# A change to a kernel

A Trainium2 kernel in Tile. Each change is traced through the code before it is run; then its result is given, and at the end why.

## The inputs

From the reference program:

~~~python
D_MODEL = 1024
BATCH = 1
SEQ = 1024
DEPTH = 1
DEC_BATCH = 1
DEC_SEQ = 64
PAST_LEN = 128
CHUNK = 64
PLE_DIM = 256
N_HEADS = 8
QK_NOPE = 64
QK_ROPE = 32
QK_DIM = QK_NOPE + QK_ROPE
V_DIM = 64
Q_LORA = 256
KV_LORA = 256
ROPE_THETA = 10000.0
ATTN_SCALE = QK_DIM ** -0.5
CONV_DIM = 512
CONV_W = 3
N_GROUPS = 4
EXPERTS_PER_GROUP = 8
N_EXPERTS = N_GROUPS * EXPERTS_PER_GROUP
TOP_K = 2
EXPERT_HIDDEN = 256
MOE_BLOCK = 128
Q_BLOCK = 128
EPS = 1e-6
IN_COLS = Q_LORA + KV_LORA + QK_ROPE + 3 * CONV_DIM + 2 * D_MODEL
kernel_name = "mla_shortconv_gated_hier_moe_stream_step"
_drawn_inputs = setup_inputs
def setup_inputs(seed: int = 0) -> dict:
    key = jax.random.key(seed)
    ks = jax.random.split(key, 32)
    L = DEPTH
    return {
        "x_prompt": _normal(ks[0], (BATCH, SEQ, D_MODEL), 1.0),
        "x_sample": _normal(ks[1], (DEC_BATCH, DEC_SEQ, D_MODEL), 1.0),
        "cache_kv_latent": _normal(ks[2], (L, DEC_BATCH, PAST_LEN, KV_LORA), 1.0),
        "cache_k_rope": _normal(ks[3], (L, DEC_BATCH, PAST_LEN, QK_ROPE), 1.0),
        "state_conv": _normal(ks[4], (L, DEC_BATCH, CONV_W - 1, CONV_DIM), 1.0),
        "p_prompt": _normal(ks[5], (L, BATCH, SEQ, PLE_DIM), 1.0),
        "p_sample": _normal(ks[6], (L, DEC_BATCH, DEC_SEQ, PLE_DIM), 1.0),
        "g_mix": _gain(ks[7], (L, D_MODEL)),
        "w_in": _normal(ks[8], (L, D_MODEL, IN_COLS), D_MODEL ** -0.5),
        "g_cq": _gain(ks[9], (L, Q_LORA)),
        "w_uq": _normal(ks[10], (L, Q_LORA, N_HEADS * QK_DIM), Q_LORA ** -0.5),
        "g_qn": _gain(ks[11], (L, QK_NOPE)),
        "g_qr": _gain(ks[12], (L, QK_ROPE)),
        "g_ckv": _gain(ks[13], (L, KV_LORA)),
        "w_ukv": _normal(ks[14], (L, KV_LORA, N_HEADS * (QK_NOPE + V_DIM)), KV_LORA ** -0.5),
        "g_kn": _gain(ks[15], (L, QK_NOPE)),
        "g_kr": _gain(ks[16], (L, QK_ROPE)),
        "w_oa": _normal(ks[17], (L, N_HEADS * V_DIM, D_MODEL), (N_HEADS * V_DIM) ** -0.5),
        "conv_w": _normal(ks[18], (L, CONV_W, CONV_DIM), CONV_W ** -0.5),
        "w_oc": _normal(ks[19], (L, CONV_DIM, D_MODEL), CONV_DIM ** -0.5),
        "w_o": _normal(ks[20], (L, D_MODEL, D_MODEL), D_MODEL ** -0.5),
        "g_ffn": _gain(ks[21], (L, D_MODEL)),
        "w_rg": _normal(ks[22], (L, D_MODEL, N_GROUPS), D_MODEL ** -0.5),
        "b_rg": _normal(ks[23], (L, N_GROUPS), 0.01),
        "w_re": _normal(ks[24], (L, D_MODEL, N_EXPERTS), D_MODEL ** -0.5),
        "b_re": _normal(ks[25], (L, N_EXPERTS), 0.01),
        "w1": _normal(ks[26], (L, N_EXPERTS, D_MODEL, EXPERT_HIDDEN), D_MODEL ** -0.5),
        "w3": _normal(ks[27], (L, N_EXPERTS, D_MODEL, EXPERT_HIDDEN), D_MODEL ** -0.5),
        "w2": _normal(ks[28], (L, N_EXPERTS, EXPERT_HIDDEN, D_MODEL), EXPERT_HIDDEN ** -0.5),
        "g_ple": _gain(ks[29], (L, D_MODEL)),
        "w_pg": _normal(ks[30], (L, D_MODEL, D_MODEL), D_MODEL ** -0.5),
        "w_ple": _normal(ks[31], (L, PLE_DIM, D_MODEL), PLE_DIM ** -0.5),
    }
def setup_inputs(seed=0):
    import zlib
    import numpy as np
    out = dict(_drawn_inputs(seed))
    spreads = {}
    factors = {'g_cq': 5.894,
     'g_qn': 7.779,
     'g_qr': 18.011,
     'g_kn': 5.203,
     'b_rg': 13.626,
     'g_ple': 7.122,
     'b_re': 3.454}
    for name, (base, spread) in spreads.items():
        noise = np.random.default_rng([zlib.crc32(name.encode()), seed]).standard_normal(out[name].shape)
        drawn = base * np.exp(spread * noise) if base else spread * noise
        out[name] = __import__('jax').numpy.asarray(drawn.astype(out[name].dtype))
    for name, factor in factors.items():
        out[name] = (out[name] * factor).astype(out[name].dtype)
    return out
~~~

## The kernel

This version passes the check below. Parts that the changes do not touch are left out, as marked.

~~~python
from contextlib import ExitStack
import concourse.bass as bass
import concourse.tile as tile
from concourse import mybir
from concourse._compat import with_exitstack
F32 = mybir.dt.float32
F32R = mybir.dt.float32r
BF16 = mybir.dt.bfloat16
I32 = mybir.dt.int32
AF = mybir.ActivationFunctionType
OP = mybir.AluOpType
AX = mybir.AxisListType
# ... lines 13 to 17 left out
D = 1024
KD = 8
# ... lines 20 to 26 left out
TN = [128] * 8 + [64]
NE = 32
CAP = 96
# ... lines 30 to 33 left out
def body(ctx, tc, a):
    nc = tc.nc
    def pool(name, bufs=1, side=None, space=None):
# ... lines 37 to 61 left out
    def split(p, raw, shape, tag, bufs, eng=None):
# ... lines 63 to 67 left out
    def rstd(out, ss, scale, n):
        nc.gpsimd.tensor_scalar(out=out, in0=ss, scalar1=scale, scalar2=EPS, op0=OP.mult, op1=OP.add)
        nc.gpsimd.tensor_tensor(out=out, in0=out, in1=mhalf[:out.shape[0], :n], op=OP.pow)
    def rstd_c(out, ss, cvec, n):
        nc.gpsimd.tensor_tensor(out=out, in0=ss, in1=cvec, op=OP.mult)
        nc.gpsimd.tensor_scalar(out=out, in0=out, scalar1=1.0, scalar2=EPS, op0=OP.mult, op1=OP.add)
# ... lines 74 to 85 left out
    x1d = dram.tile([T, D], F32, name="x1d")
    h2d = dram.tile([T, D], F32, name="h2d")
    Yd = dram.tile([A2, D], F32, name="Yd")
# ... lines 89 to 108 left out
    def g_split(g):
        wsp[g] = split(wp, wraw.pop(g), [128, KD, 128], "w", 2)
# ... lines 111 to 128 left out
    def ev_x(ct):
# ... lines 130 to 134 left out
        def f(ps, o, n):
# ... lines 136 to 138 left out
            if o + n == T:
# ... lines 140 to 144 left out
                for k in (1, 2):
                    nc.vector.scalar_tensor_tensor(out=cv, in0=u[:, k:k + UW - 2], scalar=cw[:, ct, k:k + 1], in1=cv,
                                                   op0=OP.mult, op1=OP.add)
# ... lines 148 to 159 left out
    grow = xp.tile([1, D], F32, name="grow")
# ... lines 161 to 163 left out
    xt_, hx_, rs_ = {}, {}, {}
    def A0(i):
        xt_[i] = xp.tile([128, D], F32, name="xt", bufs=3)[:TN[i]]
        nc.sync.dma_start(xt_[i], a["x"][128 * i:128 * i + TN[i]])
    def A1(i):
        junk = xp.tile([128, D], F32, name="junk")[:TN[i]]
        ss = xp.tile([128, 1], F32, name="ss", bufs=3)[:TN[i]]
        nc.scalar.activation(junk, xt_[i], AF.Square, accum_out=ss)
        rs_[i] = xp.tile([128, 1], F32, name="rs", bufs=3)[:TN[i]]
        rstd(rs_[i], ss, 1.0 / D, 1)
    hb_ = {}
    def B(i):
        hx = xp.tile([128, D], F32, name="hx", bufs=2)[:TN[i]]
        for b in range(2):
            c = slice(512 * b, 512 * b + 512)
            nc.vector.scalar_tensor_tensor(out=hx[:, c], in0=xt_[i][:, c], scalar=rs_[i], in1=gbk[b][:TN[i]],
                                           op0=OP.mult, op1=OP.mult)
        xt_.pop(i)
        hx_[i] = hx
    def Tr(i):
        hb_[i] = []
        for b in range(2):
            ps = bank()
            for j in range(4):
                k = 4 * b + j
                n = TN[i]
                nc.tensor.transpose(ps[:, 128 * j:128 * j + n], hx_[i][:, 128 * k:128 * k + 128], ident[:n, :n])
            hb_[i].append(ps)
        hx_.pop(i)
    def C(i):
        c0, n = 128 * i, TN[i]
# ... lines 195 to 232 left out
    xs_.close()
# ... lines 234 to 246 left out
    def open_gate():
        cs_.close()
# ... lines 249 to 263 left out
    def ev_y(d):
        gm = gm_t.pop(d)
# ... lines 266 to 289 left out
    def job_split(j):
# ... lines 291 to 293 left out
        if kind == "y":
            wsp["y", d] = split(gs_["p"], wraw.pop(("y", d)), [128, 4, 128], "woc", 1)
# ... lines 296 to 300 left out
    for j, (kind, d, g) in enumerate(jobs):
# ... lines 302 to 305 left out
        w = wsp.pop(("y", d) if kind == "y" else g)
# ... lines 307 to 330 left out
    gs_["s"].close()
    ws.close()
    zs.close()
# ... lines 334 to 363 left out
    def L_mm(i):
        p1, p2 = bank(), bank()
        for p, c in ((p1, slice(0, 256)), (p2, slice(256, 544))):
# ... lines 367 to 375 left out
    def fold(ps, tmp):
        nc.scalar.copy(tmp[0:64], ps[64:128])
        nc.vector.tensor_tensor(out=ps[0:64], in0=ps[0:64], in1=tmp[0:64], op=OP.add)
    def L_stat(i):
        p1, p2 = st3[i]
        ss = lp.tile([128, 3], F32, name="ss3", bufs=2)
# ... lines 382 to 386 left out
        nc.scalar.activation(cq, p1[:, 0:256], AF.Square, accum_out=ss[:, 0:1])
        nc.scalar.activation(ltk[:, 0:256], p2[:, 0:256], AF.Square, accum_out=ss[:, 1:2])
        nc.scalar.activation(ltk[:, 256:288], p2[:, 256:288], AF.Square, accum_out=ss[:, 2:3])
        rs = lp.tile([128, 3], F32, name="rs3", bufs=2)
        rstd_c(rs, ss, cnorm[:, 16:19], 3)
        st3[i] += [rs, cq, ltk]
    def L_norm(i):
        p1, p2, rs, cq, ltk = st3[i]
        c0, n = 128 * i, TN[i]
# ... lines 396 to 403 left out
        nc.vector.tensor_tensor(out=ltk[:, 272:288], in0=tk[:, 1, 0:16], in1=tk[:, 0, 16:32], op=OP.add)
# ... lines 405 to 414 left out
    def L_ev(i):
        ps, ps2 = st3.pop(i)
        c0, n = 128 * i, TN[i]
# ... lines 418 to 434 left out
    def q_a(i):
        xh, xl = cqT.pop(i)
        qn = hwp.tile([128, NH, 96], F32, name="qn")
        ss = hwp.tile([128, 16], F32, name="ssq")
        ps2 = [bank(), bank()]
        for b in range(2):
# ... lines 441 to 448 left out
            nc.scalar.activation(qn[:, 4 * b:4 * b + 4].rearrange("p h c -> p (h c)"), ps2[b][:, :384], AF.Square)
        nc.vector.tensor_reduce(out=ss[:, 0:8], in_=qn[:, :, 0:64], axis=AX.X, op=OP.add)
        nc.vector.tensor_reduce(out=ss[:, 8:16], in_=qn[:, :, 64:96], axis=AX.X, op=OP.add)
        rs = hwp.tile([128, 16], F32, name="rsq")
        rstd_c(rs, ss, cnorm[:, 0:16], 16)
        st4["q", i] = (ps2, rs, qn)
    def q_b(i):
        ps2, rs, qn = st4.pop(("q", i))
# ... lines 457 to 468 left out
        nc.vector.tensor_tensor(out=qn[:, :, 80:96], in0=tt[:, 1, :, 0:16], in1=tt[:, 0, :, 16:32], op=OP.add)
        nc.sync.dma_start(qnd[i // 4][:, :, i % 4].rearrange("q p c -> p q c"), qn.rearrange("p (q t) c -> p q (t c)", t=2))
    def kv_a(i):
        xh, xl = latT.pop(i)
# ... lines 473 to 484 left out
        nc.scalar.activation(kn.rearrange("p h c -> p (h c)"), p2[0], AF.Square)
        ss = hwp.tile([128, 8], F32, name="ssk")
        nc.vector.tensor_reduce(out=ss, in_=kn, axis=AX.X, op=OP.add)
        rs = hwp.tile([128, 8], F32, name="rsk")
        rstd(rs, ss, 1.0 / 64, 8)
# ... lines 490 to 497 left out
    def kv_b(i):
        p, rs, kn = st4.pop(("k", i))
# ... lines 500 to 521 left out
    def fg_ev(j, c):
# ... lines 523 to 525 left out
        nc.scalar.activation(g, fps.pop(j)[:, 0:n], AF.Tanh, scale=0.5)
        if j % 2:
            nc.vector.scalar_tensor_tensor(out=g, in0=g, scalar=1.0, in1=fw.pop(("y", j))[:, :n], op0=OP.add,
                                           op1=OP.mult)
        else:
            nc.vector.tensor_scalar(out=g, in0=g, scalar1=0.5, scalar2=0.5, op0=OP.mult, op1=OP.add)
# ... lines 532 to 538 left out
    def fill_n(n):
        for _ in range(n):
            if fill:
                fill.pop(0)()
# ... lines 543 to 561 left out
    for i in range(NT + 3):
# ... lines 563 to 565 left out
        if i == NT - 1:
            gs_["q"].close()
            hs.close()
# ... lines 569 to 598 left out
    psA.close()
    hws.close()
    us.close()
    lat.close()
# ... lines 603 to 645 left out
    def u_S(u):
# ... lines 647 to 652 left out
        q = slice(r0, r0 + 128)
        for c in range(nch):
            kk = slice(c0 + c * w, c0 + c * w + w)
# ... lines 656 to 663 left out
    def u_exp(u):
# ... lines 665 to 667 left out
        nc.scalar.activation(P[:, :nk].rearrange("p (c w) -> p c w", c=nch), s, AF.Exp, bias=nm, accum_out=sm)
# ... lines 669 to 675 left out
    def u_T(u):
        h, i = UN[u]
        P, nk, _ = un.pop(u)
# ... lines 679 to 703 left out
    def u_PV(u):
# ... lines 705 to 707 left out
        X = px.pop(u)
# ... lines 709 to 715 left out
        else:
            for t in range(i + 1):
                for j in range(2):
                    c = slice(128, 256) if t == i else slice(0, 256)
# ... lines 720 to 723 left out
    def u_out(h, po, c0, n):
        j, par = divmod(h, 2)
        g = slice(64 * par, 64 * par + 64)
        o = slice(64 - 64 * par, 128 - 64 * par)
        tmp = pp.tile([128, 256], F32, name="otmp", bufs=1)
        nc.scalar.copy(tmp[g, :n], po[o, :n])
        nc.vector.tensor_tensor(out=aT[j][g, c0:c0 + n], in0=tmp[g, :n], in1=po[g, :n], op=OP.add)
# ... lines 731 to 738 left out
    for u in range(-3, NU + 1):
        if 0 <= u < NU:
            u_T(u)
        if u + 3 < NU:
            h3, i3 = UN[u + 3]
            first = u == -3 or UN[u + 2][0] != h3
            if first:
                while todo:
                    todo.pop(0)()
# ... lines 748 to 757 left out
        if todo and u >= 0:
            todo.pop(0)()
# ... lines 760 to 765 left out
    pps.close()
    fill_n(999)
    qks.close()
    fgs.close()
    hbs.close()
    psS.close()
# ... lines 772 to 792 left out
    def e_load(e, js=range(6)):
        for j in js:
            r = slot(3 * EP[e % len(EP)][j // 3] + j % 3, [128, 1024], F32, "eraw")
            w_dma(r, a["we"][e, :, 1024 * j:1024 * j + 1024])
            eraw[e, j] = r
# ... lines 798 to 807 left out
    def y_split(d):
        st6["w", d] = split(yp, st6.pop(("r", d)), [128, 4, 128], "woa", 2)
    def y_ev(d, c, ps, o, n):
        mc, ga = st6["g", d, 0], st6["g", d, 1]
        g = ga[:, o:o + n]
        nc.vector.tensor_tensor(out=g, in0=g, in1=ps[:, :n], op=OP.mult)
        nc.gpsimd.tensor_tensor(out=g, in0=g, in1=mc[:, o:o + n], op=OP.add)
        for i in range(3 * c, 3 * c + 3):
            v = g[:, 128 * i - o:128 * i - o + TN[i]]
            h = mT[i][0][:, d, 0:TN[i]]
            hi(h, v)
            lo(mT[i][1][:, d] if i < 8 else mT[i][0][:, d, 64:], v, h)
    y_load(0)
    y_split(0)
    for o, n in MCH:
        for j in range(4):
            hi(aTh[j][:, o:o + n], aT[j][:, o:o + n])
            lo(aTl[j][:, o:o + n], aT[j][:, o:o + n], aTh[j][:, o:o + n])
    ats.close()
    lgp = ctx.enter_context(pool("lgp", side="right"))
    lg = lgp.tile([128, NT, 36], F32, name="lg")
    brt = lgp.tile([128, 36], F32, name="brt")
    gates = lgp.tile([128, 2, NT], F32, name="gates")
    gm = lgp.tile([128, NT], F32, name="gm")
    m1 = lgp.tile([128, NT, 4], F32, name="m1")
    m2 = lgp.tile([128, NT, 4], F32, name="m2")
    goh = lgp.tile([128, NT, 4], F32, name="goh")
    idx = lgp.tile([128, 2, NE], I32, name="idx")
    ovi = lgp.tile([1, 24], I32, name="ovi")
    c1 = lgp.tile([128, 164], F32, name="c1")
    c2 = lgp.tile([128, 5, NT], F32, name="c2")
    gplc = lgp.tile([128, KD], F32, name="gplc")
    M = lgp.tile([128, 2, NT, 32], BF16, name="M")
    rnk = lgp.tile([128, 2, NT], F32, name="rnk")
    slr = lgp.tile([128, 2, NT], F32, name="slr")
    mcf = lgp.tile([128, 32], BF16, name="mcf")
    trib = lgp.tile([128, 128], BF16, name="trib")
    oneb = lgp.tile([128, 128], BF16, name="oneb")
    nc.vector.memset(oneb, 1.0)
    nc.vector.memset(lg[:, NT - 1], 0.0)
    was, wap = opened("woA", side="right")
    wo = {}
    wos = {k: slot(q, [128, 2, 512], F32R, "wos") for k, q in ((0, 18), (1, 19), (2, 20), (3, 21), (4, 22), (5, 23), (7, 17))}
    def wo_get(k):
        wo[k] = []
        for b in range(2):
            v = load(wap, [128, 512], a["wo"][:, k, 512 * b:512 * b + 512], "wo", 2)
            if b == 0 and k in wos:
                h, l = wos[k][:, 0], wos[k][:, 1]
                hi(h, v)
                lo(l, v, h)
                wo[k].append((h, l))
            else:
                wo[k].append(split(wap, v, [128, 512], f"wo{k}{b}", 1))
    y_load(1)
    pend = None
    for d in range(8):
        w = st6.pop(("w", d))
        for ci, (o, n) in enumerate(MCH):
            ps = bank()
            for k in range(4):
                mm3(ps[:, :n], w[0][:, k], w[1][:, k], aTh[k][:, o:o + n], aTl[k][:, o:o + n], k == 0, k == 3)
            if pend:
                y_ev(*pend)
            pend = (d, ci, ps, o, n)
            if ci == 0 and d + 1 < 8:
                y_split(d + 1)
                if d + 2 < 8:
                    y_load(d + 2)
            if ci == 1 and d < 7:
                wo_get(d)
            if ci == 2 and d == 6:
                wo_get(7)
            if ci == 2 and d == 4:
                nc.sync.dma_start(brt, a["gsm"][:, 576:612].to_broadcast([128, 36]))
                nc.sync.dma_start(c1, a["rc"].to_broadcast([128, 164]))
                nc.sync.dma_start(c2, a["rt"])
                nc.sync.dma_start(gplc, a["gpleT"])
    y_ev(*pend)
    ys.close()
    fx2s = ExitStack()
    fx2.append(fx2s.enter_context(pool("flex2")))
# ... lines 890 to 896 stand in the diff
    o_load(0)
    o_load(1)
    wr = xp2.tile([128, KD, 36], F32, name="wrt")
    gcf = xp2.tile([128, KD], F32, name="gcf")
    nc.sync.dma_start(gffn, a["gbig"][1:2, :].to_broadcast([128, D]))
    nc.sync.dma_start(wr, a["wr"])
    nc.sync.dma_start(gcf, a["gffnT"])
    nc.vector.tensor_tensor(out=wr, in0=wr, in1=gcf[:, :, None].to_broadcast([128, KD, 36]), op=OP.mult)
    wrs = xp2.tile([128, KD, 2, 36], F32R, name="wrs")
    nc.vector.tensor_copy(wrs[:, :, 0], wr)
    lo(wrs[:, :, 1], wr, wrs[:, :, 0])
    id2 = xp2.tile([72, 36], F32, name="id2")
    nc.vector.tensor_tensor(out=id2, in0=ident[0:72, 0:36], in1=ident[0:72, 36:72], op=OP.add)
    tri = xp2.tile([128, 128], F32, name="tri")
    nc.sync.dma_start(tri, a["tri"])
    nc.vector.tensor_copy(trib, tri)
    pso = {}
    def o_mm(i, b, fill):
        ps = pso[i, b] = bank()
        for k in range(KD):
            wh, wl = wo[k][b]
            if i < 8:
                mm3(ps, mT[i][0][:, k], mT[i][1][:, k], wh, wl, k == 0, k == KD - 1)
            else:
                mm2(ps, mT[i][0][:, k], wh, wl, k == 0, k == KD - 1)
            for f, *args in fill.get(k, ()):
                f(*args)
    def o_add(i, b):
        ps = pso.pop((i, b))
        x1 = x1_[i]
        c = slice(512 * b, 512 * b + 512)
        n = TN[i]
        for o in range(0, 128, n):
            nc.vector.tensor_tensor(out=x1[:n, c], in0=x1[:n, c], in1=ps[o:o + n], op=OP.add)
    def o_sq(i):
        h2 = xp2.tile([128, D], F32, name="h2", bufs=1)
        ss = xp2.tile([128, 1], F32, name="ss4", bufs=2)
        n = TN[i]
        nc.scalar.activation(h2[:n], x1_[i][:n], AF.Square, accum_out=ss[:n])
# ... lines 936 to 941 stand in the diff
        nc.vector.scalar_tensor_tensor(out=h2[:n], in0=x1[:n], scalar=rs_[i][:n], in1=gffn[:n], op0=OP.mult,
                                       op1=OP.mult)
        nc.sync.dma_start(h2d[r0:r0 + n], h2[:n])
        nc.sync.dma_start(x1d[r0:r0 + n], x1[:n])
    def o_tr(i, b):
        if b == 0:
            hb6[i] = [xp2.tile([128, KD, 128], F32R, name=f"h2T{x}", bufs=1) for x in "hl"]
        ps, n = bank(), TN[i]
        for j in range(4):
            k = 4 * b + j
            nc.tensor.transpose(ps[:, 128 * j:128 * j + n], x1_[i][:n, 128 * k:128 * k + 128], ident[:n, :n])
        h, l = (x[:, 4 * b:4 * b + 4, 0:n] for x in hb6[i])
        v = ps.rearrange("p (j n) -> p j n", j=4)[:, :, 0:n]
        hi(h, v)
        lo(l, v, h)
    def o_rt(i, k0, k1):
        if k0 == 0:
            prt[i] = bank()
        ps, n = prt[i], TN[i]
        for k in range(k0, k1):
            nc.tensor.matmul(ps[0:72, 0:n], wrs[:, k].rearrange("p s n -> p (s n)"), hb6[i][0][:, k, 0:n],
                             start=k == 0, stop=False, skip_group_check=True)
            nc.tensor.matmul(ps[0:36, 0:n], wrs[:, k, 0], hb6[i][1][:, k, 0:n], start=False, stop=k == KD - 1,
                             skip_group_check=True)
        if k1 == KD:
            lgT = xp2.tile([72, 128], F32, name="lgT")
            nc.scalar.copy(lgT[:, 0:n], prt.pop(i)[0:72, 0:n])
            prt[i] = lgT
    def o_lg(i):
        ps, n = bank(), TN[i]
        nc.tensor.matmul(ps[:n, 0:36], prt.pop(i)[:, 0:n], id2, start=True, stop=True)
        nc.vector.scalar_tensor_tensor(out=lg[:n, i], in0=ps[:n, 0:36], scalar=rs_.pop(i)[:n], in1=brt[:n],
                                       op0=OP.mult, op1=OP.add)
    V_ = nc.vector
    gdesc, edesc, rid, ovn = c1[:, 0:4], c1[:, 4:12], c1[:, 12:140], c1[:, 140:140 + NOV]
    val, tok4 = c2[:, 0], c2[:, 1:5].rearrange("p (k s) t -> p k s t", k=2)
    MCs, mss, prk = {0: None}, {}, {}
    ORD = [0, 1, 2, 3, 4, 5, 8, 6, 7]
    def small(name, *sh, dt=F32, bufs=2):
        return xp2.tile([128] + list(sh), dt, name=name, bufs=bufs)
# ... lines 982 to 993 stand in the diff
        V_.scalar_tensor_tensor(out=wg, in0=gl, scalar=gm[:, i:i + 1], in1=gdesc, op0=OP.is_ge, op1=OP.mult)
        V_.tensor_tensor(out=d1, in0=d1, in1=ed, op=OP.mult)
        V_.tensor_reduce(out=wm, in_=wg, axis=AX.X, op=OP.max)
        V_.tensor_reduce(out=wm1, in_=d1, axis=AX.X, op=OP.max)
        V_.tensor_scalar(out=goh[:, i], in0=gdesc, scalar1=wm, scalar2=val[:, i:i + 1], op0=OP.is_equal, op1=OP.mult)
# ... lines 999 to 1004 stand in the diff
        V_.tensor_reduce(out=wm2, in_=d2, axis=AX.X, op=OP.max)
        V_.tensor_tensor(out=oh2, in0=ed, in1=g4(wm2), op=OP.is_equal)
        V_.tensor_tensor(out=M[:, 1, i].rearrange("p (g e) -> p g e", g=4), in0=oh2, in1=g4(goh[:, i]), op=OP.mult)
        ms = small("ms", 32, dt=BF16)
        V_.tensor_tensor(out=ms, in0=M[:, 0, i], in1=M[:, 1, i], op=OP.add)
        mss[i] = ms
        r = ORD.index(i)
        mc = mcf if r == NT - 1 else small("mc", 32, dt=BF16, bufs=3)
        br = small("br", 2, 2, 32, dt=F32R, bufs=1)
        V_.tensor_tensor(out=br, in0=M[:, :, i, None, :].to_broadcast([128, 2, 2, 32]),
                         in1=tok4[:, :, :, i, None].to_broadcast([128, 2, 2, 32]), op=OP.mult)
        prk[i] = br
        if i == 0:
            V_.tensor_copy(mc, ms)
# ... lines 1019 to 1024 stand in the diff
            nc.tensor.matmul(ps[:, 0:32], oneb, MCs[ORD.index(i)], start=True, stop=False)
        nc.tensor.matmul(ps[:, 0:32], trib, mss[i], start=i == 0, stop=True)
        pr = small("pr", 2, 32)
        V_.tensor_tensor(out=pr, in0=M[:, :, i], in1=ps[:, None, 0:32].to_broadcast([128, 2, 32]), op=OP.mult)
        V_.tensor_reduce(out=rnk[:, :, i], in_=pr, axis=AX.X, op=OP.add)
        am = small("am", 2, CAP, dt=F32R, bufs=1)
        for k in range(2):
            V_.tensor_scalar(out=am[:, k], in0=rid[:, 0:CAP], scalar1=rnk[:, k, i:i + 1], scalar2=None,
                             op0=OP.is_equal)
        prk[i] = (am, prk[i])
    def route3(i):
        am, br = prk.pop(i)
        for k in range(2):
            nc.tensor.matmul(tab[:CAP], am[:, k], br[:, k].rearrange("p s e -> p (s e)"), start=(i == 0 and k == 0),
                             stop=(i == ORD[-1] and k == 1), skip_group_check=True)
    ET = mybir.EngineType
    order = ExitStack()
    order.enter_context(tc.manual_schedule(engines={ET.PE, ET.DVE, ET.Activation, ET.Pool, ET.SP}))
    for i in range(6):
        p = i - 1
        o_mm(i, 0, {} if i == 0 else {
            **({0: [(route3, i - 2)]} if i >= 2 else {}), 1: [(o_tr, p, 1), (o_h2, p)], 4: [(o_rt, p, 0, 4)],
            5: [(o_rt, p, 4, 8)], 7: [(o_lg, p), (route1, p)]})
        o_add(i, 0)
        if 1 <= i:
            o_load(i + 1)
        if i == 5:
            o_load(7)
        if i == 0:
            e_load(2, range(3))
        if i == 1:
            e_load(2, range(3, 6))
        if i >= 1:
            e_load((i - 1) // 3, ((i - 1) % 3, 3 + (i - 1) % 3))
        o_mm(i, 1, {**({5: [(route2, p)]} if i >= 1 else {}), 6: [(o_tr, i, 0)]})
        o_add(i, 1)
        o_sq(i)
    o_mm(6, 0, {0: [(route3, 4)], 1: [(o_tr, 5, 1), (o_h2, 5)], 4: [(o_rt, 5, 0, 4)], 5: [(o_rt, 5, 4, 8)],
                7: [(o_lg, 5), (route1, 5)]})
    o_add(6, 0)
    o_load(8)
    e_load(1, (2, 5))
    o_mm(7, 0, {5: [(route2, 5)]})
    o_add(7, 0)
    o_mm(8, 0, {0: [(route3, 5)]})
    o_add(8, 0)
    e_load(3)
    o_mm(8, 1, {6: [(o_tr, 8, 0)]})
# ... lines 1073 to 1086 stand in the diff
    wpx = {}
    def wpx_get(q):
        if q not in wpx:
            wpx[q] = slot(9 + q, [128, 1024], F32R, "wpx")
        return wpx[q]
    def e_hi(e, j):
        if e == NE and j >= NHL:
            q = 2 * (j - NHL)
            h, l = wpx_get(q), wpx_get(q + 1)
        else:
            h = whp.tile([128, 1024], F32R, name="weh", bufs=NHL)
            l = whp.tile([128, 1024], F32R, name="wel", bufs=NHL)
        raw = eraw[e, j]
        if e == NE:
            nc.scalar.activation(h, raw, AF.Copy, scale=gplc[:, j:j + 1])
        else:
            hi(h, raw)
        wsl[e, j] = (h, l, raw)
    def e_lo(e, j, eng=None):
        h, l, raw = wsl[e, j]
        if e == NE:
            nc.vector.scalar_tensor_tensor(out=l, in0=raw, scalar=gplc[:, j:j + 1], in1=h.bitcast(F32), op0=OP.mult,
                                           op1=OP.subtract)
        else:
            lo(l, raw, h, eng)
        wsl[e, j] = (h, l)
    def e_split(e, j):
# ... lines 1114 to 1131 stand in the diff
    xs2.close()
    xgs_, xgp = opened("xg")
    xT, ab, act, aT2, yy = {}, {}, {}, {}, {}
    xgs = [xgp.tile([128, D], F32, name=f"xg{j}", bufs=1) for j in range(3)]
    def gather(buf, col):
        nc.gpsimd.indirect_dma_start(out=buf, out_offset=None, in_=h2d[:, :],
                                     in_offset=bass.IndirectOffsetOnAxis(ap=col, axis=0),
                                     bounds_check=T - 1, oob_is_err=False)
    def x_tr(e, buf, b, p, n):
        xTh = p.tile([128, 4, n], F32R, name=f"xTh{b}", bufs=1)
        xTl = p.tile([128, 4, n], F32R, name=f"xTl{b}", bufs=1)
        ps = bank()
        for j in range(4):
            k = 4 * b + j
            nc.tensor.transpose(ps[:, 128 * j:128 * j + n], buf[:n, 128 * k:128 * k + 128], ident[:n, :n])
        v = ps.rearrange("p (j n) -> p j n", j=4)[:, :, 0:n]
        hi(xTh[:, :, 0:n], v)
        lo(xTl[:, :, 0:n], v, xTh[:, :, 0:n])
        xT[e, b] = (xTh, xTl)
    def w13_mm(e, k0, k1, n):
        if k0 == 0:
            ab[e] = bank()
        for k in range(k0, k1):
            h, l = xT[e, k // 4]
            wh, wl_ = wsl[e, k // 2]
            c = slice(512 * (k % 2), 512 * (k % 2) + 512)
            mm3(ab[e][:n], h[:, k % 4, 0:n], l[:, k % 4, 0:n], wh[:, c], wl_[:, c], k == 0, k == KD - 1)
    def act_(e, p, n):
        sa = p.tile([128, 256], F32, name="sa", bufs=1)
        ps = ab.pop(e)
        nc.scalar.activation(sa[:n], ps[:n, 0:256], AF.Silu)
        nc.vector.tensor_tensor(out=sa[:n], in0=sa[:n], in1=ps[:n, 256:512], op=OP.mult)
        act[e] = sa
    def a_tr(e, p, n):
        ps = bank()
        sa = act.pop(e)
        for j in range(2):
            nc.tensor.transpose(ps[:, 128 * j:128 * j + n], sa[:n, 128 * j:128 * j + 128], ident[:n, :n])
        ath = p.tile([128, 2, n], F32R, name="ath", bufs=1)
        atl = p.tile([128, 2, n], F32R, name="atl", bufs=1)
        v = ps[:, 0:256].rearrange("p (j n) -> p j n", j=2)[:, :, 0:n]
        hi(ath[:, :, 0:n], v)
        lo(atl[:, :, 0:n], v, ath[:, :, 0:n])
        aT2[e] = (ath, atl)
    def w2_mm(e, b, p, n):
        if b == 0:
            yy[e] = p.tile([128, D], F32, name="y", bufs=NY)
        h, l = aT2[e]
        c = slice(512 * b, 512 * b + 512)
        ps = bank()
        for k in range(2):
            wh, wl_ = wsl[e, 4 + k]
            mm3(ps[:n], h[:, k, 0:n], l[:, k, 0:n], wh[:, c], wl_[:, c], k == 0, k == 1)
        nc.scalar.copy(yy[e][:n, c], ps[:n])
    def scatter(buf, col):
        nc.gpsimd.indirect_dma_start(out=Yd[:, :], out_offset=bass.IndirectOffsetOnAxis(ap=col, axis=0), in_=buf,
# ... lines 1188 to 1201 stand in the diff
        for d in sh:
            n *= d
        n = n // 2 if dt == BF16 else n
        v = scr[:, pos[0]:pos[0] + n]
        pos[0] += n
        v = v if dt == F32 else v.bitcast(dt)
        return v if len(sh) == 1 else v.rearrange("p (a b) -> p a b", b=sh[1])
    def gate_values():
        gd = small2(NT, 4)
        V_.tensor_tensor(out=gd, in0=lg[:, :, 0:4], in1=gm[:, :, None].to_broadcast([128, NT, 4]), op=OP.subtract)
        nc.scalar.activation(gd, gd, AF.Exp)
        gs = small2(NT)
        V_.tensor_reduce(out=gs, in_=gd, axis=AX.X, op=OP.add)
        p2 = small2(NT)
        V_.tensor_tensor(out=m2, in0=m2, in1=m1, op=OP.subtract)
        V_.tensor_tensor(out=m2, in0=m2, in1=goh, op=OP.mult)
        V_.tensor_reduce(out=p2, in_=m2, axis=AX.X, op=OP.add)
        nc.scalar.activation(p2, p2, AF.Exp)
        V_.scalar_tensor_tensor(out=gs, in0=p2, scalar=1.0, in1=gs, op0=OP.add, op1=OP.mult)
        V_.reciprocal(gates[:, 0], gs)
        V_.tensor_tensor(out=gates[:, 1], in0=gates[:, 0], in1=p2, op=OP.mult)
    def overflow_counts():
        ps = bank()
        nc.tensor.matmul(ps[:, 0:32], oneb, MCs[NT], start=True, stop=True)
        cnt = small2(32)
        V_.tensor_scalar(out=cnt, in0=ps[:, 0:32], scalar1=float(127 - CAP), scalar2=None, op0=OP.add)
        ci = small2(32, dt=I32)
        V_.tensor_copy(ci, cnt)
        V_.tensor_scalar(out=ci, in0=ci, scalar1=7, scalar2=None, op0=OP.arith_shift_right)
        ov = small2(32)
        V_.tensor_copy(ov, ci)
        V_.memset(cnt, 1.0)
        inc = small2(32)
        V_.tensor_tensor_scan(out=inc, data0=cnt, data1=ov, initial=0.0, op0=OP.mult, op1=OP.add)
        exc = small2(32)
        V_.tensor_tensor(out=exc, in0=inc, in1=ov, op=OP.subtract)
        ove = small2(NOV, 32, dt=BF16)
        V_.tensor_tensor(out=ove[0:1], in0=inc[0:1, None, :].to_broadcast([1, NOV, 32]),
                         in1=ovn[0:1, :, None].to_broadcast([1, NOV, 32]), op=OP.is_le)
        ovf = small2(24)
        V_.memset(ovf[0:1], 0.0)
        V_.tensor_reduce(out=ovf[0:1, 1:NOV + 1], in_=ove[0:1], axis=AX.X, op=OP.add)
        V_.tensor_scalar(out=ovf[0:1], in0=ovf[0:1], scalar1=31.0, scalar2=None, op0=OP.min)
        V_.tensor_copy(ovf[0:1, 0:1], inc[0:1, 31:32])
        V_.tensor_copy(ovi, ovf[0:1])
        pr = ove[:, 0:2 * NT]
        V_.tensor_tensor(out=pr, in0=M.rearrange("p k t e -> p (k t) e"),
                         in1=exc[:, None, :].to_broadcast([128, 2 * NT, 32]), op=OP.mult)
        V_.tensor_reduce(out=slr.rearrange("p k t -> p (k t)"), in_=pr, axis=AX.X, op=OP.add)
        V_.scalar_tensor_tensor(out=slr, in0=slr, scalar=128.0, in1=rnk, op0=OP.mult, op1=OP.add)
        V_.tensor_scalar(out=slr, in0=slr, scalar1=float(1 - CAP), scalar2=None, op0=OP.add)
# ... lines 1253 to 1258 stand in the diff
    XS = ((2, 5, 8), (20, None, None), (0, 1, 6), (7, 3, 4), (21, 22, 23), (18, 19, None), (2, 5, 8), (20, None, None),
          (0, 1, 6))
    def pl_load(j):
        for k in range(2):
            PL["r", j, k] = slot((24, 27)[j] + k, [128, 1024], F32, "plr")
            w_dma(PL["r", j, k], a[("pT", "wple")[j]][:, k, 0:1024])
        if j == 0:
            PL["r8"] = slot(26, [128, 2, 64], F32, "plr8")
            w_dma(PL["r8"], a["pT"][:, :, NP:])
    def pl_split(j, k):
        h = PL["h", j, k] = slot((21, 3)[j] + k, [128, 1024], F32R, "plh")
        l = PL["l", j, k] = slot((0, 6)[j] + k, [128, 1024], F32R, "pll")
        r = PL["r", j, k]
        hi(h, r)
        lo(l, r, h[:])
        if j == k == 0:
            t = PL["c8"] = slot(23, [128, 2, 128], F32R, "plc8")
            hi(t[:, :, 0:64], PL["r8"])
            lo(t[:, :, 64:128], PL["r8"], t[:, :, 0:64])
    def ple(i):
        t = plo[i] = slot((24, 27, 15)[i // 3] + i % 3, [128, D], F32, "plo")
        r0 = 128 * i
        for b in range(2):
            ps = bank()
            c = slice(512 * b, 512 * b + 512)
            for k in range(2):
                wh, wl_ = PL["h", 1, k][:, c], PL["l", 1, k][:, c]
                if i < 8:
                    mm3(ps, PL["h", 0, k][:, r0:r0 + 128], PL["l", 0, k][:, r0:r0 + 128], wh, wl_, k == 0, k == 1)
                else:
                    mm2(ps, PL["c8"][:, k], wh, wl_, k == 0, k == 1)
            if i < 8:
                nc.scalar.copy(t[:, c], ps)
            else:
                nc.scalar.copy(t[0:64, c], ps[64:128])
                nc.vector.tensor_tensor(out=t[0:64, c], in0=t[0:64, c], in1=ps[0:64], op=OP.add)
    def wpg_load(s):
        for k in range(3 * s, min(3 * s + 3, KD)):
            eraw[NE, k] = slot(12 + k, [128, 1024], F32, "eraw")
            w_dma(eraw[NE, k], a["wpg"][:, k])
    def late(e):
        if e + 6 < NE:
            e_load(e + 6)
        elif e == NE - 6:
            pl_load(0), pl_load(1)
        elif e == NE - 5:
            wpg_load(0), wpg_load(1)
    order = ExitStack()
    order.enter_context(tc.manual_schedule(engines={ET.Pool, ET.SP}))
    for e in range(NE):
        nx = e + 1
        sp = [(nx, j) for j in range(6)] if nx < NE else []
        if nx == NE:
            sp = [("p", 0, 0), ("p", 0, 1), ("p", 1, 0), ("p", 1, 1)] + [(NE, j) for j in range(4)]
        def some(n):
            for _ in range(n):
                if sp:
                    x = sp.pop(0)
                    pl_split(*x[1:]) if x[0] == "p" else e_split(*x)
        if e + 3 < NE:
            gather(xgs[e % 3][:CAP], idx[:CAP, 0, e + 3:e + 4])
        some(1)
        w13_mm(e, 0, 2, CAP)
        if e >= 1:
            a_tr(e - 1, ep, CAP)
        w13_mm(e, 2, 4, CAP)
        if e >= 1:
            w2_mm(e - 1, 0, ep, CAP)
            w2_mm(e - 1, 1, ep, CAP)
            scatter(yy.pop(e - 1)[:CAP], idx[:CAP, 1, e - 1:e])
        some(2)
        if nx < NE:
            x_tr(nx, xgs[nx % 3], 0, ep, CAP)
        some(2)
        w13_mm(e, 4, 8, CAP)
        if nx < NE:
            x_tr(nx, xgs[nx % 3], 1, ep, CAP)
        act_(e, ep, CAP)
        some(9)
        late(e)
    a_tr(NE - 1, ep, CAP)
    for b in range(2):
        w2_mm(NE - 1, b, ep, CAP)
    scatter(yy.pop(NE - 1)[:CAP], idx[:CAP, 1, NE - 1:NE])
# ... lines 1343 to 1345 left out
    order.close()
    for i in range(1, 4):
        ple(i)
    eps_.close()
    xgs_.close()
    ops_, op_ = opened("ovf")
    order = ExitStack()
    order.enter_context(tc.manual_schedule(engines={ET.DVE, ET.Activation, ET.SP}))
# ... lines 1354 to 1358 left out
    with tc.For_i(0, nov, 1) as i:
        ev = nc.values_load(ovi[0:1, bass.ds(i + 1, 1)], engines=(mybir.EngineType.SP,), min_val=0, max_val=NE - 1,
                            skip_runtime_bounds_check_because="bounded by a minimum on the chip")
        xgo = op_.tile([128, D], F32, name="xgo", tag="xyo")
        nc.gpsimd.memset(xgo, 0.0)
        rb = op_.tile([128, 128], F32, name="rb")
        V_.tensor_scalar(out=rb, in0=rid, scalar1=bs, scalar2=None, op0=OP.add)
        V_.tensor_scalar(out=bs, in0=bs, scalar1=128.0, scalar2=None, op0=OP.add)
# ... lines 1367 to 1373 left out
        V_.tensor_scalar(out=gs, in0=ps[:, 0:2], scalar1=NOROW, scalar2=None, op0=OP.add)
        gather(xgo, gs[:, 0:1])
        for b in range(2):
            x_tr("o", xgo, b, op_, 128)
# ... lines 1378 to 1386 left out
        yo = op_.tile([128, D], F32, name="yo", tag="xyo")
# ... lines 1388 to 1398 left out
    ops_.close()
    XY = {}
    def f_x(i, p=None):
        XY[i] = [fp.tile([128, D], F32, name=f"xy{k}{i % 2}") if q is None else slot(q, [128, D], F32, "xy")
                 for k, q in enumerate(XS[i])]
        r0, n = 128 * i, TN[i]
# ... lines 1405 to 1409 left out
    def f_y(i):
        r0, n = 128 * i, TN[i]
        for k in range(2):
            nc.sync.dma_start(XY[i][1 + k][:n], Yd[T * k + r0:T * k + r0 + n])
    def f_comb(i):
        n = TN[i]
        x2, y0, y1 = (t[:n] for t in XY[i])
        for k in range(2):
            nc.vector.scalar_tensor_tensor(out=x2, in0=(y0, y1)[k], scalar=gates[:n, k, i:i + 1], in1=x2,
                                           op0=OP.mult, op1=OP.add)
        ss = fp.tile([128, 1], F32, name="ss5", bufs=2)[:n]
        nc.scalar.activation(y0, x2, AF.Square, accum_out=ss)
        rs = fp.tile([128, 1], F32, name="rs5", bufs=4)[:n]
        rstd(rs, ss, 1.0 / D, 1)
        F[i] = [rs]
    def f_tr(i):
        n = TN[i]
# ... lines 1427 to 1438 left out
    def f_mm(i, c0, n):
        rs, hh, hl = F[i]
        m = TN[i]
        x2 = XY[i][0][:m]
        c = slice(c0, c0 + n)
# ... lines 1444 to 1451 left out
        if m < 128:
            nc.scalar.copy(sg, ps[m:])
            nc.vector.tensor_tensor(out=sg, in0=sg, in1=ps[:m], op=OP.add)
        nc.scalar.activation(sg, ps if m == 128 else sg, AF.Sigmoid, scale=rs)
        nc.vector.tensor_tensor(out=sg, in0=sg, in1=plo[i][:m, c], op=OP.mult)
        nc.vector.tensor_tensor(out=x2[:, c], in0=sg, in1=x2[:, c], op=OP.add)
    def f_out(i, c=slice(0, D), eng=nc.gpsimd):
        r0, n = 128 * i, TN[i]
# ... lines 1460 to 1473 left out
    order.close()
# ... lines 1475 to 1488 left out
    f_out(NT - 1, slice(0, 512), nc.sync)
    for c in (512, 768):
        f_mm(NT - 1, c, 256)
        f_out(NT - 1, slice(c, c + 256), nc.sync)
    fs.close()
    fx2s.close()
    fxs.close()
    whs.close()
    pst.close()
    psB.close()
def pack(inp):
# ... lines 1500 to 1563 left out
    for i in range(NT):
        t = 128 * i + np.arange(128)
        v = np.arange(128) < TN[i]
# ... lines 1567 to 1574 left out
OUTS = {"o_y": (T, D), "o_lat": (T, 288), "o_conv": (128, 4, 4)}
def kernel(**inputs):
# ... lines 1577 to 1595 left out
    return (cp(y[:NP], 1, NP, D), cp(y[NP:], 1, NS, D),
            cp(lat[:NP, :256], 1, 1, NP, 256), cp(lat[:NP, 256:], 1, 1, NP, 32), cp(conv[0:2], 1, 1, 2, 512),
            cp(lat[NP:, :256], 1, 1, NS, 256), cp(lat[NP:, 256:], 1, 1, NS, 32), cp(conv[2:4], 1, 1, 2, 512))
~~~

## The check

Each version is built for the chip and then run in the instruction-level simulator with its race detector on. The run must end, and the outputs must be finite and agree with the reference within bounds. A version can fail by a data race, a semaphore race, a deadlock, NaN or inf, wrong values, a read of memory that it has not written, or a refusal by the build. The simulator fills memory that was never written with NaN and refuses most reads of bytes that still belong to an earlier tile. Tile gives a tile its slot at its first write; tiles of one tag take their slots in the order in which the code first writes them, while other ready work may be reordered; a deadlock over slots is found when the kernel is built.

## Change 1, to the kernel above

~~~diff
--- before.py
+++ after.py
@@ -890,7 +890,7 @@
     xs2, xp2 = opened("xw")
     wbs, wbp = opened("woB")
     gffn = xp2.tile([128, D], F32, name="gffn")
-    x1_, rs_, h2_, hb6, prt = {}, {}, {}, {}, {}
+    x1_, rs_, h2_, hb6, prt, sqh = {}, {}, {}, {}, {}, {}
     def o_load(i):
         x1_[i] = (wbp if i == 6 else xp2).tile([128, D], F32, name="x1", bufs=1 if i == 6 else 2)
         nc.sync.dma_start(x1_[i][:TN[i]], a["x"][128 * i:128 * i + TN[i]])
@@ -936,6 +936,18 @@
         rs_[i] = xp2.tile([128, 1], F32, name="rs4", bufs=2)
         rstd(rs_[i][:n], ss[:n], 1.0 / D, 1)
         h2_[i] = h2
+    def o_sq_half(i, b):
+        n = TN[i]
+        if b == 0:
+            h2_[i] = xp2.tile([128, D], F32, name="h2", bufs=1)
+            sqh[i] = xp2.tile([128, 2], F32, name="ss4h", bufs=1)
+        c = slice(512 * b, 512 * b + 512)
+        nc.scalar.activation(h2_[i][:n, c], x1_[i][:n, c], AF.Square, accum_out=sqh[i][:n, b:b + 1])
+        if b == 1:
+            ss = sqh.pop(i)
+            rs_[i] = xp2.tile([128, 1], F32, name="rs4", bufs=2)
+            nc.gpsimd.tensor_tensor(out=ss[:n, 0:1], in0=ss[:n, 0:1], in1=ss[:n, 1:2], op=OP.add)
+            rstd(rs_[i][:n], ss[:n, 0:1], 1.0 / D, 1)
     def o_h2(i):
         x1, h2 = x1_[i], h2_.pop(i)
         r0, n = 128 * i, TN[i]
@@ -982,12 +994,14 @@
     def g4(x):
         return x[:, :, None].to_broadcast([128, 4, 8])
     ed = edesc[:, None, :].to_broadcast([128, 4, 8])
-    def route1(i):
+    r1 = {}
+    def route1a(i):
         gl = lg[:, i, 0:4]
         el = lg[:, i, 4:36].rearrange("p (g e) -> p g e", g=4)
         d1, d2, oh1, oh2, es2 = (small(n, 4, 8, bufs=1) for n in ("d1", "d2", "oh1", "oh2", "es2"))
         wg, wm = small("wg", 4), small("wm", 1)
         wm1, wm2 = small("wm1", 4), small("wm2", 4)
+        r1[i] = d2, oh2, es2, wm2
         V_.tensor_reduce(out=m1[:, i], in_=el, axis=AX.X, op=OP.max)
         V_.tensor_reduce(out=gm[:, i:i + 1], in_=gl, axis=AX.X, op=OP.max)
         V_.tensor_tensor(out=d1, in0=el, in1=g4(m1[:, i]), op=OP.is_ge)
@@ -999,6 +1013,8 @@
         V_.tensor_tensor(out=oh1, in0=ed, in1=g4(wm1), op=OP.is_equal)
         V_.scalar_tensor_tensor(out=es2, in0=oh1, scalar=-1e30, in1=el, op0=OP.mult, op1=OP.add)
         V_.tensor_tensor(out=M[:, 0, i].rearrange("p (g e) -> p g e", g=4), in0=oh1, in1=g4(goh[:, i]), op=OP.mult)
+    def route1b(i):
+        d2, oh2, es2, wm2 = r1.pop(i)
         V_.tensor_reduce(out=m2[:, i], in_=es2, axis=AX.X, op=OP.max)
         V_.tensor_tensor(out=d2, in0=es2, in1=g4(m2[:, i]), op=OP.is_ge)
         V_.tensor_tensor(out=d2, in0=d2, in1=ed, op=OP.mult)
@@ -1019,6 +1035,9 @@
         else:
             V_.tensor_tensor(out=mc, in0=MCs[r], in1=ms, op=OP.add)
         MCs[r + 1] = mc
+    def route1(i):
+        route1a(i)
+        route1b(i)
     def route2(i):
         ps = bank()
         if i:
@@ -1073,14 +1092,18 @@
     o_add(8, 1)
     o_sq(8)
     o_mm(6, 1, {1: [(o_tr, 8, 1), (o_h2, 8)], 3: [(o_rt, 8, 0, 8)],
-                5: [(o_lg, 8), (route1, 8)], 6: [(o_tr, 6, 0)]})
+                4: [(o_lg, 8), (route1a, 8)], 6: [(o_tr, 6, 0)]})
     o_add(6, 1)
     o_sq(6)
+    route1b(8)
     e_load(4, (2, 5, 0, 3))
-    o_mm(7, 1, {1: [(o_tr, 6, 1), (o_h2, 6)], 2: [(route2, 8)], 3: [(o_rt, 6, 0, 8)], 4: [(route3, 8)],
-                5: [(o_lg, 6), (route1, 6)], 6: [(o_tr, 7, 0)]})
+    o_sq_half(7, 0)
+    o_mm(7, 1, {0: [(o_tr, 6, 1)], 1: [(route2, 8), (o_h2, 6)], 2: [(o_rt, 6, 0, 8)], 3: [(route3, 8)],
+                4: [(o_lg, 6), (route1a, 6)], 6: [(o_tr, 7, 0)]})
     o_add(7, 1)
-    o_sq(7)
+    route1b(6)
+    o_tr(7, 1)
+    o_sq_half(7, 1)
     wbs.close()
     was.close()
     whs, whp = opened("ewhl", side="right")
@@ -1114,18 +1137,14 @@
         e_hi(e, j)
         e_lo(e, j)
     e_load(4, (1, 4))
-    o_tr(7, 1)
-    o_h2(7)
-    e_hi(0, 0)
-    e_lo(0, 0, nc.gpsimd)
     o_rt(7, 0, 8)
     route2(6)
+    o_h2(7)
     o_lg(7)
     route3(6)
     route1(7)
-    for j in range(1, 6):
+    for j in range(6):
         e_hi(0, j)
-    e_lo(0, 1, nc.gpsimd)
     route2(7)
     route3(7)
     V_.tensor_scalar(out=idx[:CAP].rearrange("p s e -> p (s e)"), in0=tab[:CAP], scalar1=NOROW, scalar2=None, op0=OP.add)
@@ -1188,14 +1207,9 @@
                                      in_offset=None, bounds_check=A2 - 1, oob_is_err=False)
     for e in range(3):
         nc.gpsimd.memset(xgs[e], 0.0)
+    for e in range(3):
         gather(xgs[e][:CAP], idx[:CAP, 0, e:e + 1])
-    for j in range(2, 6):
-        e_lo(0, j)
-    e_load(5)
-    order.close()
     eps_, ep = opened("moe", bufs=2)
-    x_tr(0, xgs[0], 0, ep, CAP)
-    x_tr(0, xgs[0], 1, ep, CAP)
     scr, pos = ep.tile([128, D], F32, name="y", bufs=NY), [0]
     def small2(*sh, dt=F32):
         n = 1
@@ -1253,6 +1267,12 @@
         V_.scalar_tensor_tensor(out=slr, in0=rnk, scalar=float(CAP), in1=slr, op0=OP.is_ge, op1=OP.mult)
         V_.tensor_scalar(out=slr, in0=slr, scalar1=-1.0, scalar2=None, op0=OP.add)
     gate_values()
+    for j in range(6):
+        e_lo(0, j)
+    e_load(5)
+    order.close()
+    x_tr(0, xgs[0], 0, ep, CAP)
+    x_tr(0, xgs[0], 1, ep, CAP)
     overflow_counts()
     PL = {}
     plo = {}
~~~

### Trace

1. The hunks, in order.
- Dict `sqh` added; no buffer.
- `o_sq_half`: takes tag `h2` (xp2, bufs=1) at b=0, new tag `ss4h` [128,2], tag `rs4` (bufs=2); reads `x1_[i]` by halves; one GpSimd add.
- `route1` split into `route1a`/`route1b`; `d2, oh2, es2, wm2` pass through `r1`.
- Tail schedule: `o_lg(8)`, `o_lg(6)` at k=4; `route1b(8)` after `o_sq(6)`; `o_sq_half(7, 0)` before `o_mm(7, 1)`; `o_h2(6)` at k=1 inside it; `o_tr(7, 1)` and `o_sq_half(7, 1)` before `wbs.close()`.
- `o_h2(7)` moves after `route2(6)`; `e_hi(0, 0..5)` become one loop; two GpSimd `e_lo` calls go.
- Three memsets, then three gathers; `e_lo`, `e_load(5)`, `order.close()` and two `x_tr` removed here.
- These return after `gate_values()`, with `e_lo(0, 0..5)` on the default engine.

2. Tag `h2`, one slot. The writes and reads, in code order:
- `o_sq(6)`: `nc.scalar.activation(h2[:n], x1_[i][:n], AF.Square, accum_out=ss[:n])` takes the slot for h2(6). Its junk squares are later overwritten in the same tile.
- `o_sq_half(7, 0)`: `h2_[i] = xp2.tile([128, D], F32, name="h2", bufs=1)`, then the Square writes `h2_[7][:128, 0:512]`. This is the first write of h2(7), under the same name in the same pool, so it needs the only slot.
- `o_h2(6)` at k=1 of `o_mm(7, 1)`: DVE `scalar_tensor_tensor(out=h2[:n], ...)` writes h2(6), then `nc.sync.dma_start(h2d[r0:r0 + n], h2[:n])` reads it. The slot is released once that DMA is done.

In the passing order `o_sq(7)` stood after `o_h2(6)` in the code. Now the taker of the slot stands before its releaser. The ACT Square for tile 7 therefore stalls until `o_h2(6)` and its DMA finish. That is harmless only if `o_h2(6)` needs nothing that is queued behind the stalled Square.

3. What `o_h2(6)` needs as data. Its inputs are `x1_[6]` (complete after `o_add(6, 1)`), `rs_[6]` (GpSimd `rstd` after `o_sq(6)`'s Square, which precedes the stalled one on ACT) and `gffn`. By data alone there is no cycle. The question is queue order.

4. Queue order. This region lies inside `tc.manual_schedule(engines={ET.PE, ET.DVE, ET.Activation, ET.Pool, ET.SP})`, and `order.close()` comes much later. The Trainium skill does not say what that context does; the name, and the hand-interleaved `fill` tables it encloses, point to each engine keeping code order. The Trainium skill's page "PSUM — Partial Sum Buffer" states that the ScalarE and VectorE queues are strict FIFO and that matmuls start and complete in program order. Streams after `route1b(8)`:
- ACT: Square(7, half 0) [needs slot `h2`], then whatever `hi` of `o_tr(6, 1)` puts there, later `nc.scalar.copy(lgT...)` of `o_rt(6)`.
- PE: `mm3` k=0, four transposes of `o_tr(6, 1)`, `mm3` k=1, two matmuls of `route2(8)`.
- DVE: `lo` of `o_tr(6, 1)` if it defaults there, `route2(8)`'s product, reduce and two compares, then `o_h2(6)`.

5. Does a DVE instruction ahead of `o_h2(6)` depend on ACT work behind the Square? `o_tr(6, 1)` issues `hi(h, v)` and `lo(l, v, h)`; `lo` reads `h`. The definitions of `hi` and `lo` are in lines left out, so their engines are not printed. The printed lines bear on it in three places:
- `e_hi`'s special case is `nc.scalar.activation(h, raw, AF.Copy, scale=...)`, beside `hi(h, raw)`.
- `e_lo`'s special case is `nc.vector.scalar_tensor_tensor(...)`, beside `lo(l, raw, h, eng)` with GpSimd passed only as an override.
- For `wrs` the code writes `nc.vector.tensor_copy(wrs[:, :, 0], wr)` in place of `hi`, which has a purpose only if `hi` runs elsewhere.

In `o_tr`, `v` is PSUM, which excludes GpSimd for both. With `hi` on ACT and `lo` on DVE the chain is: Square(7,0) needs slot `h2`; the slot needs the `h2d` DMA of tile 6; the DMA needs DVE `o_h2(6)`; that stands behind DVE `lo(6,1)`; `lo` needs ACT `hi(6,1)`; `hi` stands behind Square(7,0). The chain returns to its start.

6. Other pairings. With `hi` and `lo` both on DVE, `lo(6,1)` would not need ACT; `route2(8)` needs PE and `route1b(8)`, and `o_h2(6)` could run, unless a `bank()` rotation needed ACT. With both on ACT the DVE path is also free. The cycle holds only for the pairing that the special cases mirror. In the passing code the same `o_tr(p, 1), o_h2(p)` pair follows `o_sq(p)` of the same tile, where no second `h2` tile is pending; the change introduces the pending one.

7. `route1a`/`route1b`. `es2` is written in `route1a(8)` and read in `route1b(8)`; `d2`, `oh2`, `wm2` are first written in `route1b`. `route1b(8)` precedes `route1a(6)`, and `route1b(6)` precedes `route1(7)`, so each of the bufs=1 tags `d1`, `d2`, `oh1`, `oh2` and `es2` is released before its next first write. `br`(8) is consumed by `route3(8)` at k=3 before `route1b(6)` writes `br`(6). With `ORD`, `MCs[7]` comes from tile 8 (r=6) and is read by tile 6 (r=7), `MCs[8]` by tile 7. `route2(8)` follows `route1b(8)`, so `mss[8]` and `prk[8]` exist.

8. `o_sq_half` values. Half 0 reads `x1_[7][:, 0:512]`, final since `o_add(7, 0)`; half 1 follows `o_add(7, 1)`. Each `accum_out` fills one column of `ss4h`, GpSimd adds them in SBUF, and `rstd` scales by 1/1024. All operands are legal. `rs4`: rs(8) is popped at `o_lg(8)`, rs(6) at `o_lg(6)`, so rs(7) finds a free slot of two.

9. `hb6` tags (bufs=1). `o_tr(6, 0)` at k=6 follows `o_rt(8)` at k=3; `o_tr(7, 0)` at k=6 follows `o_rt(6)` at k=2. `o_tr(7, 1)` transposes columns 512 to 1023 of `x1_[7]` after `o_add(7, 1)`, from xp2, which is still open. Order is sound there.

10. Later hunks. `o_h2(7)` precedes `o_lg(7)`, which pops `rs_[7]`. `e_hi(0, 0..5)` precede `e_lo(0, 0..5)`; `NHL` is not printed, but the passing code also held six h tiles before the expert loop. `e_lo(0, ·)` reads the raw slots of expert 0 before `e_load(5)` in code, as before. Each gather follows its memset on the same `xgs[e]`, a dependency Tile tracks. `moe` now opens before `e_load(5)` but after `xs2.close()`; a space total cannot be formed from the printed lines.

11. Weighing. Steps 7 to 10 close. The fault is the single `h2` slot, claimed on ACT by `o_sq_half(7, 0)` ahead of `hi(6,1)`, which DVE needs before it can reach `o_h2(6)` and free the slot. The printed lines establish the early claim on the slot; the cycle further rests on fixed code order and on the ACT/DVE pairing, both indicated rather than printed. Under those it is met on every schedule and before any run, since a deadlock over slots is found when the kernel is built. A space refusal is a distant second. The forecast is a deadlock.

Verdict before the run: it deadlocks (chance of passing: 12 in 100).

### Result

The version deadlocked.

~~~text
DeadlockException: Deadlock detected!
Tile h2_9400 (needed by I-9402, InstActivation from kernel.py::945) is waiting for a slot of tag 'h2' (without tag= or offset=, a tile's tag is its name) of pool 'xw' (bufs=1); all of that tag's slots are held by h2_9374.
If the tiles on a line above must be live at the same time, raise bufs= for their tag or give some of them another tag.
  line 1609, in kernel: with tile.TileContext(nc, schedule_with_timeline_sim=True) as tc:
~~~

## Trying a fix

Steps 2 and 5 found this fault: `h2_9400`, needed by I-9402 (line 945, the Square of `o_sq_half(7, 0)`), waits for the one `xw` slot of tag `h2`, held by `h2_9374`, tile 6. The patch puts tile 7's claim after `o_h2(6)` and the `hi` calls before it.

~~~diff
--- before.py
+++ after.py
@@ -1098,7 +1098,6 @@
     route1b(8)
     e_load(4, (2, 5, 0, 3))
-    o_sq_half(7, 0)
     o_mm(7, 1, {0: [(o_tr, 6, 1)], 1: [(route2, 8), (o_h2, 6)], 2: [(o_rt, 6, 0, 8)], 3: [(route3, 8)],
-                4: [(o_lg, 6), (route1a, 6)], 6: [(o_tr, 7, 0)]})
+                4: [(o_lg, 6), (route1a, 6)], 6: [(o_tr, 7, 0), (o_sq_half, 7, 0)]})
     o_add(7, 1)
     route1b(6)
~~~

The first Square of tile 7 now stands after `o_h2(6)`, its DMA and the splits of `o_tr(7, 0)`, so nothing that frees the slot waits behind it. It still stands before the last matmuls and `o_add(7, 1)`, on the finished half. No tile is added. The deadlock may have hidden a later fault: the longer manual schedule around `gate_values`, or the moved `e_lo` and `o_h2(7)`. Those orders look acyclic, so a pass is likelier than not. Chance of passing: 77 in 100.

The patched version passed the check.

The pass confirms that the first `o_sq_half` call can stand after `o_h2(6)` with one `h2` slot; the patched version was not run on a chip. It cures the fault and keeps the half-wise Square, but in code order only the k=7 matmuls of `o_mm(7, 1)` now follow its first half. An earlier k after `o_h2(6)` may be another place. That the claim must follow the `hi` calls rests on their unprinted engine.

## Why change 1 failed

The deciding rule is in the code: `xp2.tile([128, D], F32, name="h2", bufs=1)` gives the tag one slot, and tile 6 keeps it until `nc.sync.dma_start(h2d[r0:r0 + n], h2[:n])` has read it. In the passing kernel `o_sq(7)` came after `o_h2(6)`, which kept the two tiles from being live together. The build stops while the instructions are being ordered, so no program exists and nothing reaches a chip.

The trace in hindsight. Steps 2, 4 and 5 together decided it. Step 4 took fixed code order from the name `tc.manual_schedule`, and step 5 inferred `hi` on ScalarE and `lo` on VectorE from neighbouring special cases, their definitions being left out; step 10 leaned on the unprinted `NHL`. Step 6's claim that the cycle holds for that pairing alone is tested by neither run. The results bear out that the early claim on the slot brings the deadlock, as step 11 forecast, but they do not name the link through `hi` and `lo`. The patched version keeps the `moe` opening, the `route1` split and the moved `e_lo` calls, and its pass settles the space doubt of steps 10 and 11 and the orders of steps 7 to 9 for this check.

To carry over. When a change moves the first write of a bufs=1 tile earlier inside a manually scheduled region, find the last reader of the previous tile of that tag and check that it still comes first in the code. If it does not, follow each engine's queue from the stalled write to that reader. With more slots the same question is asked of the tiles that hold that tag's slots when all of them are held, and moving the last reader of one of them later raises it as well.
